# A change to a kernel

A Trainium2 kernel in raw Bass. Each change is traced through the code before it is run; then its result is given, and at the end why.

## The inputs

From the reference program:

~~~python
D_MODEL = 1024
BATCH = 1
SEQ = 256
DEPTH = 1
HG_HEADS = 4
HG_KDIM = 128
HG_VDIM = 128
HG_F = HG_HEADS * HG_KDIM
HG_V = HG_HEADS * HG_VDIM
HG_CHUNK = 64
MLA_HEADS = 8
MLA_NOPE = 64
MLA_ROPE = 32
MLA_VDIM = 64
MLA_QK = MLA_NOPE + MLA_ROPE
MLA_Q_RANK = 256
MLA_KV_RANK = 128
ATTN_BLOCK = 128
ROPE_THETA = 10000.0
N_GROUPS = 8
EXPERTS_PER_GROUP = 8
N_EXPERTS = N_GROUPS * EXPERTS_PER_GROUP
TOP_K = 2
D_EXPERT = 256
MOE_BLOCK = 128
PLE_DIM = 256
EPS = 1e-6
IN_WIDTHS = (HG_F, HG_F, HG_F, HG_V, HG_V, MLA_Q_RANK, MLA_KV_RANK, MLA_ROPE, D_MODEL, D_MODEL)
D_IN = HG_F * 3 + HG_V * 2 + MLA_Q_RANK + MLA_KV_RANK + MLA_ROPE + 2 * D_MODEL
GRID_W = 64
CTX_LEN = 256
CONV_W = 1024
CONV_K = 3
N_HEADS = 16
HEAD_DIM = 64
ATTN_W = N_HEADS * HEAD_DIM
WIN_ROWS_MAX = 8
WIN_COLS = 16
ROPE_BASE = 10000.0
N_BRANCH = 2
IN_SIZES = [CONV_W] * 4 + [ATTN_W] * 4 + [D_MODEL] * N_BRANCH
IN_COLS = sum(IN_SIZES)
K_OFF = 4 * CONV_W + ATTN_W
V_END = 4 * CONV_W + 3 * ATTN_W
def setup_inputs(seed=0):
    out = dict(first_inputs(seed))
    for name, value in second_inputs(seed + 1).items():
        if name != "x":
            out[name + "_2"] = value
    return out
def setup_inputs(seed=0):
    import zlib
    import numpy as np
    out = dict(_drawn_inputs(seed))
    spreads = {}
    factors = {'mla_qa_norm': 3.095,
     'mla_kva_norm': 3.132,
     'q_norm': 4.651,
     'k_norm': 4.314,
     'b_rg': 13.382,
     'b_re': 24.449,
     'conv_b_2': 8.0,
     'rpb_2': 31.596,
     'hg_lb': 3.985,
     'ln_ple': 4.85,
     'b_mod_2': 3.412,
     'post_g_2': 3.894}
    for name, (base, spread) in spreads.items():
        noise = np.random.default_rng([zlib.crc32(name.encode()), seed]).standard_normal(out[name].shape)
        drawn = base * np.exp(spread * noise) if base else spread * noise
        out[name] = __import__('jax').numpy.asarray(drawn.astype(out[name].dtype))
    for name, factor in factors.items():
        out[name] = (out[name] * factor).astype(out[name].dtype)
    return out
~~~

## The kernel

This version passes the check below. Parts that the changes do not touch are left out, as marked.

~~~python
from contextlib import ExitStack
import numpy as np
import concourse.bass as bass
from concourse import mybir
F32 = mybir.dt.float32
I32 = mybir.dt.int32
U8 = mybir.dt.uint8
ALU = mybir.AluOpType
ACT = mybir.ActivationFunctionType
AX_X = mybir.AxisListType.X
P = 128
T = 256
TT = T // P
D = 1024
DK = D // P
# ... lines 16 to 18 left out
MH, NOPE, ROPE, VD = 8, 64, 32, 64
QK = NOPE + ROPE
# ... lines 21 to 24 left out
ROUNDS = (T - NG) // SLOT + NG
# ... lines 26 to 31 left out
RING = 8
# ... lines 33 to 92 left out
def build(nc, a, out):
    with ExitStack() as ctx:
        sems = {}
        def S(name):
            if name not in sems:
                sems[name] = ctx.enter_context(nc.semaphore(name))
            return sems[name]
        def sb(name, shape, dt=F32):
            return ctx.enter_context(nc.sbuf_tensor(name, shape, dt))
        ring = sb("ring", [P, RING, 2048])
        X = sb("X", [P, TT, D])
        HN = sb("HN", [P, TT, D])
# ... lines 105 to 111 left out
        RB = sb("RB", [P, 72])
        RW = sb("RW", [P, DK, 72])
        LNM = sb("LNM", [P, DK])
        PG = sb("PG", [P, D])
        POSI = sb("POSI", [P, TT], I32)
        SM = sb("SM", [P, 1200])
        RT = sb("RT", [P, 16], I32)
        sm_at = [0]
        def small(*shape):
            n = int(np.prod(shape))
            v = SM[:, sm_at[0]:sm_at[0] + n]
            sm_at[0] += n
            if len(shape) == 2:
                v = v.rearrange("p (a b) -> p a b", a=shape[0])
            if len(shape) == 3:
                v = v.rearrange("p (a b c) -> p a b c", a=shape[0], b=shape[1])
            return v
        AR = sb("AR", [P, 25152])
        def area(at, *shape):
            n = int(np.prod(shape))
            assert at + n <= 25152, (at, shape)
            v = AR[:, at:at + n]
            if len(shape) == 2:
                v = v.rearrange("p (a b) -> p a b", a=shape[0])
            if len(shape) == 3:
                v = v.rearrange("p (a b c) -> p a b c", a=shape[0], b=shape[1])
            if len(shape) == 4:
                v = v.rearrange("p (a b c d) -> p a b c d", a=shape[0], b=shape[1], c=shape[2])
            return v
# ... lines 141 to 146 left out
        def over(ap, *shape):
            return ap.to_broadcast([P] + list(shape))
        ident = const("ident")
# ... lines 150 to 157 left out
        M0 = 12288
# ... lines 159 to 163 left out
        QKM = area(M0 + 3648, 2, TT, MH * QK)
# ... lines 165 to 180 left out
        PRAW = area(5120, TT, T)
        PTR = area(5632, 2, T)
# ... lines 183 to 193 left out
        LGT = area(E0 + 5760, TT, 72)
        GEX = area(E0 + 5904, NG, EPG)
        SG = area(E0, 2, TT, T)
# ... lines 197 to 212 left out
        YF = area(E0 + 10256, TT, D)
        MODT = small(16, 2)
        CC = small(DK, 32)
        CSG = small(DK, 2)
        ACOL = small(2, DK)
        LBF = small(8)
        LBR = small(8)
        NHALF = small(32)
# ... lines 221 to 226 stand in the diff
        POSF, KQ, RED = small(2), small(TT, 16), small(TT, 16)
        MX, NMX, SUM, RSM = small(2, 2), small(2, 2), small(2, 2), small(2, 2)
        MX2, NMX2, SUM2, RSM2 = small(2), small(2), small(2), small(2)
        GMX, GEXP, GSM, PGR = small(2), small(TT, 8), small(2), small(2)
        VAL, VMX, GOH = small(TT, 8), small(2), small(TT, 8)
        EL, EL2, M1, M2, O1, O2 = small(TT, 8), small(TT, 8), small(2), small(2), small(TT, 8), small(TT, 8)
# ... lines 233 to 239 left out
        B = [ctx.enter_context(nc.psum_tensor(f"bank{i}", [P, 512], F32)) for i in range(8)]
# ... lines 241 to 281 left out
        NA = len(fills)
# ... lines 283 to 297 left out
        last_result = {f: i for i, (_, f, _, _, _) in enumerate(results)}
        of = {}
# ... lines 300 to 306 left out
        emptied, _n = {}, {"dve": 0, "act": 0}
# ... lines 308 to 313 left out
        def wait_result(eng, i):
            n, v = ready_sem(i)
            eng.wait_ge(S(n), v)
        bank_no = [2 + n % 2 if r[0] in ("kc", "vc") else n % 4 for n, r in enumerate(results)]
        def bank_of(i):
            return B[bank_no[i]]
# ... lines 320 to 328 left out
        NM = len(moe_order)
        M_BASE = NA % RING
        def moe_slot(j):
            return (M_BASE + j) % RING
        slot_sum, slot_after = {}, []
        for _j, _key in enumerate(moe_order):
# ... lines 335 to 340 stand in the diff
            return f % RING if f < NA else c_slot(f)
        def slot_view(f):
            _, k, n = fills[f]
# ... lines 344 to 349 stand in the diff
        block = ctx.enter_context(nc.Block())
        @block.sync
        def _(sp):
            sp.dma_start(X[:], a["x"][0].rearrange("(t p) d -> p t d", p=P)).then_inc(S("x_in"), 16)
            sp.dma_start(CST[:], a["consts"]).then_inc(S("early_in"), 16)
            sp.wait_ge(S("early_in"), EARLY)
            def stream_a():
                for f in range(NA):
                    if f >= RING:
# ... lines 359 to 367 stand in the diff
                else:
                    for w, name in enumerate(("w1", "w3")):
# ... lines 370 to 380 stand in the diff
            with sp.Fori(0, rounds - 1) as r:
                g = sp.value_load(RT[0:1, bass.ds(r + 2, 1)], min_val=0, max_val=NG - 1)
                for j in range(NM):
                    sp.wait_ge(S("moe_used"), r * NM + (NM + j - RING + 1))
                    expert_dma(j, g)
            used = sp.value_load(RT[0:1, 14:15], min_val=4 * NM - RING, max_val=ROUNDS * NM)
            for f in range(NA, NA + NC_):
                if f - NA < RING:
                    sp.wait_ge(S("moe_used"), used + (f - NA + 1))
# ... lines 390 to 398 stand in the diff
            else:
                pe.wait_ge(S(f"arr_c{slot_of(f)}"), 16 * ((f - NA) // RING + 1))
        @block.tensor
        def _(pe):
# ... lines 403 to 424 left out
            def products(name, act):
                for i in of[name]:
                    product(i, act)
            def turn_rows(src, first_bank=4):
                for k in range(DK):
                    for t in range(TT):
                        mm = pe.transpose(B[first_bank + k // 2][:, (k % 2) * T + t * P:(k % 2) * T + t * P + P], src(k, t), ident)
                    if k % 2 == 1:
                        mm.then_inc(S("turned"), 1)
            def cols(tile):
                return lambda k, t: tile[:, t, k * P:k * P + P]
# ... lines 436 to 442 stand in the diff
            products("cq", HT)
# ... lines 444 to 450 stand in the diff
            for t in range(TT):
                mm = pe.transpose(B[5][:, t * P:t * P + P], CK[:, t, 0:P], ident)
            mm.then_inc(S("lat_ps"), 1)
            pe.wait_ge(S("latT"), 1)
            products("uq", CQT)
            products("ukv", CKT.unsqueeze(1))
            pe.wait_ge(S("silu_c"), 1)
            def modulation(i):
# ... lines 459 to 465 left out
                mm.then_inc(S("res_a"), 1)
            def modulation_sum(u):
                pe.wait_ge(S("emptied_act"), emptied[of["mod"][u]][1])
# ... lines 469 to 478 left out
            for i in sorted(of["gate"] + of["mod"]):
# ... lines 480 to 482 left out
                    modulation(i)
                if pending is not None:
# ... lines 485 to 496 stand in the diff
                    pe.wait_ge(S("qkT_even" if h % 2 == 0 else "qkT_odd"), h // 2 - 1)
                for s in range(2):
                    for t in range(TT):
                        mm = pe.transpose(B[4 + h % 4][0:QK, s * T + t * P:s * T + t * P + P],
                                          QKM[:, s, t, h * QK:h * QK + QK], ident)
# ... lines 502 to 566 left out
            for c in range(GH):
                for t in range(TT):
                    mm = pe.transpose(B[4 + c // 2][:, (c % 2) * T + t * P:(c % 2) * T + t * P + P],
                                      OM[:, t, c * P:c * P + P], ident)
            mm.then_inc(S("omT_ps"), 1)
# ... lines 572 to 578 stand in the diff
                                      OO[:, t, c, :], ident)
            mm.then_inc(S("ogT_ps"), 1)
            pe.wait_ge(S("ogT"), 1)
# ... lines 582 to 596 stand in the diff
            for t in range(TT):
                for k in range(DK):
# ... lines 599 to 604 stand in the diff
            pe.matmul(B[5][:, 8:16], ONE, GOH[:, 0, :], start=True, stop=False)
# ... lines 606 to 613 stand in the diff
                pe.wait_ge(S("sel"), at(1, 1))
                if not first:
                    pe.wait_ge(S("moe_x"), r)
                for k in range(DK):
                    for t in range(TT):
                        mm = pe.matmul(B[0][:, k * SLOT:k * SLOT + SLOT], HN[:, t, k * P:k * P + P], SEL[:, t, 0:SLOT],
# ... lines 620 to 627 left out
                def up(p):
# ... lines 629 to 631 left out
                    for half in range(2):
                        js = [moe_index[("up", 2 * p + e, half)] for e in range(2)]
                        for j in js:
                            slot_in(j, r)
# ... lines 636 to 642 stand in the diff
                                    mm.then_inc(S("moe_used"), 1)
                def turn_hidden(p):
                    pe.wait_ge(S("hid"), at(PAIRS, p + 1))
                    for c in range(2):
                        mm = pe.transpose(B[6 + p % 2][:, c * P:c * P + P], HHR[:, p % 2, c * P:c * P + P], ident)
                    mm.then_inc(S("hht_ps"), 1)
                def down(p):
                    pe.wait_ge(S("hht"), at(PAIRS, p + 1))
# ... lines 651 to 657 stand in the diff
                                               HHT[:, p % 2, c, e * SLOT:e * SLOT + SLOT], w[:, c, half * 512:half * 512 + 512],
                                               start=(p == 0 and e == 0 and c == 0),
                                               stop=(p == PAIRS - 1 and e == 1 and c == 1))
                        mm.then_inc(S("moe_used"), 1)
# ... lines 662 to 669 left out
                    for half in range(2):
                        rows = slice(half * SLOT, half * SLOT + SLOT)
                        mm = pe.matmul(B[2 * t + half][:, :], STR[rows, t * P:t * P + P], YY[rows, :], start=True, stop=True)
# ... lines 673 to 690 stand in the diff
                products(name, HT)
            for name in ("q2", "k2"):
                for n, i in enumerate(of[name]):
                    product(i, HT)
                    m = n + (4 if name == "k2" else 0)
                    pe.wait_ge(S("emptied_act"), emptied[i][1])
# ... lines 697 to 702 left out
            for i in of["v2"]:
                pe.wait_ge(S("emptied_" + emptied[i][0]), emptied[i][1])
            products("yconv", YA)
            for i in of["yconv"]:
                pe.wait_ge(S("emptied_" + emptied[i][0]), emptied[i][1])
# ... lines 708 to 749 left out
        def _(act):
# ... lines 751 to 763 left out
            act.dma_start(QKN[:, 0, :], a["q_norm"][0].partition_broadcast(P)).then_inc(S("small_in"), 16)
            act.dma_start(QKN[:, 1, :], a["k_norm"][0].partition_broadcast(P)).then_inc(S("small_in"), 16)
            act.dma_start(ONB[:], a["hg_onorm"][0].partition_broadcast(P)).then_inc(S("small_in"), 16)
            act.dma_start(POSI[:], a["positions"].rearrange("o (t p) -> p (o t)", p=P),
                          allow_slow_non_contiguous=True).then_inc(S("small_in"), 16)
# ... lines 769 to 777 left out
            def sumsq(src, tag):
                for t in range(TT):
                    ins = nc.scalar.activation(HN[:, t, :], src[:, t, :], ACT.Square, accum_out=ss[tag][:, t:t + 1])
                ins.then_inc(S("sumsq"), 1)
            def turned(tag, done, gain):
                for k in range(4, 8):
                    if k % 2 == 0:
                        act.wait_ge(S("turned"), 4 * nth(tag, TURNS) - 3 + k // 2)
                    nc.scalar.activation(HT[:, k, :], B[4 + k // 2][:, (k % 2) * T:(k % 2) * T + T], ACT.Copy,
                                         scale=gain(k)).then_inc(S(done), 1)
# ... lines 788 to 816 left out
            for n, i in enumerate(of["og"]):
                wait_result(act, i)
                nc.scalar.activation(OG[:, :, 256 * n:256 * n + 256], bank_of(i)[:, :].rearrange("p (t c) -> p t c", t=TT),
                                     ACT.Sigmoid).then_inc(S("sig"), 1)
            act.wait_ge(S("emptied_dve"), emptied[of["ckv"][0]][1])
# ... lines 822 to 825 left out
            ins.then_inc(S("sumsq"), 1)
            for n, i in enumerate(of["ukv"]):
                wait_result(act, i)
                nc.scalar.activation(KV[:, :, 256 * n:256 * n + 256], bank_of(i)[:, :].rearrange("p (t c) -> p t c", t=TT),
                                     ACT.Copy).then_inc(S("emptied_act"), 1)
            act.wait_ge(S("emptied_dve"), emptied[of["uq"][-1]][1])
            nc.scalar.activation(SQ[:, 0], QKM[:, 0].rearrange("p t (h d) -> p (t h) d", h=MH), ACT.Square)
            act.wait_ge(S("km"), 1)
            nc.scalar.activation(SQ[:, 1], QKM[:, 1].rearrange("p t (h d) -> p (t h) d", h=MH), ACT.Square)\
              .then_inc(S("sumsq"), 1)
            act.wait_ge(S("masks"), 1)
            for i in sorted(of["gate"] + of["mod"]):
                wait_result(act, i)
                n = of[results[i][0]].index(i)
                if results[i][0] == "gate":
                    nc.scalar.activation(GATE[:, 2 * n:2 * n + 2, :].rearrange("p a t -> p (a t)"), bank_of(i)[:, :],
                                         ACT.Sigmoid).then_inc(S("emptied_act"), 1)
                else:
                    if n >= 2:
                        act.wait_ge(S("mod_sum"), n - 1)
                    nc.scalar.activation(MRW[:, n % 2, :], bank_of(i)[:, 0:256], ACT.Copy).then_inc(S("emptied_act"), 1)
            act.wait_ge(S("fgate"), 1)
            nc.scalar.activation(SF[:, :, :], SF[:, :, :], ACT.Ln).then_inc(S("logf"), 1)
            for h in range(0, MH, 2):
                act.wait_ge(S("qkT_ps"), h + 1)
                nc.scalar.activation(QKT[0:QK, h, :], B[4 + h % 4][0:QK, :], ACT.Copy).then_inc(S("qkT_even"), 1)
            scale = QK ** -0.5
            def context_keys(n):
                i = of["kc"][n]
                wait_result(act, i)
                nc.scalar.activation(HN[:, n // 2, (n % 2) * 512:(n % 2) * 512 + 512], bank_of(i)[:, :], ACT.Copy)\
                  .then_inc(S("emptied_act"), 1)
            def context_values(n):
                i = of["vc"][n]
                wait_result(act, i)
                nc.scalar.activation(VC[:, :, 256 * n:256 * n + 256], bank_of(i)[:, :].rearrange("p (t c) -> p t c", t=TT),
                                     ACT.Copy).then_inc(S("emptied_act"), 1)
# ... lines 863 to 878 left out
            for n, lv in enumerate(LEVELS[:-1]):
# ... lines 880 to 883 left out
                if n == 2:
                    act.wait_ge(S("cum"), 1)
                    act.wait_ge(S("emptied_act"), emptied[of["kc"][-1]][1])
# ... lines 887 to 892 left out
            for c in range(2):
                ins = nc.scalar.activation(OTM[:, 2 * c:2 * c + 2, :].rearrange("p a t -> p (a t)"), B[4 + c][:, :], ACT.Copy)
            ins.then_inc(S("omT"), 1)
            act.wait_ge(S("gla_o"), 1)
            nc.scalar.activation(OSQ, OO.rearrange("p t h v -> p (t h) v"), ACT.Square).then_inc(S("sumsq"), 1)
            act.wait_ge(S("ogT_ps"), 1)
# ... lines 899 to 919 stand in the diff
                act.wait_ge(S("sel_ps"), at(1, 1))
                nc.scalar.activation(STR, B[2][:, 0:T], ACT.Copy).then_inc(S("str"), 1)
                def sigmoid(p):
                    act.wait_ge(S("moe_used"), at(NM, moe_index[("up", 2 * p + 1, 1)] + 1))
                    nc.scalar.activation(SGM[:, p % 2], B[3 + p % 2][:, 0:FE], ACT.Sigmoid).then_inc(S("moe_sig"), 1)
# ... lines 925 to 931 left out
                act.wait_ge(S("moe_used"), at(NM, NM))
                nc.scalar.activation(YY, B[5][:, :], ACT.Copy).then_inc(S("yy"), 1)
            moe_round(0)
            act.wait_ge(S("table"), 1)
            rounds = act.value_load(RT[0:1, 0:1], min_val=4, max_val=ROUNDS)
            with act.Fori(1, rounds) as r:
                moe_round(r)
            act.wait_ge(S("moe_x"), rounds + 0)
            sumsq(X, "ple")
            turned("ple", "pleT_act", lambda k: vec("ln_ple", k))
            for n, i in enumerate(of["ple"]):
# ... lines 943 to 950 stand in the diff
            for n, i in enumerate(of["zb"]):
                wait_result(act, i)
                nc.scalar.activation(ZB[:, 2 * n:2 * n + 2, :].rearrange("p a t -> p (a t)"), bank_of(i)[:, :],
                                     ACT.Sigmoid).then_inc(S("sig2"), 1)
            for name, dst in (("ga", GA), ("gb", GB)):
                for n, i in enumerate(of[name]):
                    wait_result(act, i)
                    nc.scalar.activation(dst[:, 2 * n:2 * n + 2, :].rearrange("p a t -> p (a t)"), bank_of(i)[:, :],
                                         ACT.Sigmoid).then_inc(S("emptied_act"), 1)
            for n, i in enumerate(of["za"]):
                wait_result(act, i)
                nc.scalar.activation(YA[:, 2 * n:2 * n + 2, :].rearrange("p a t -> p (a t)"), bank_of(i)[:, :],
                                     ACT.Sigmoid).then_inc(S("sig2"), 1)
            for n, i in enumerate(of["c"]):
                wait_result(act, i)
                nc.scalar.activation(UC[:, 2 * n:2 * n + 2, 1:T + 1], bank_of(i)[:, :].rearrange("p (a t) -> p a t", a=2),
                                     ACT.Copy).then_inc(S("emptied_act"), 1)
            for m, i in enumerate(of["q2"] + of["k2"]):
# ... lines 969 to 971 left out
                nc.scalar.activation(RAW[:, m % 2, :], bank_of(i)[:, :], ACT.Copy).then_inc(S("emptied_act"), 1)
            act.wait_ge(S("conv"), 8)
            for n, i in enumerate(of["v2"]):
                wait_result(act, i)
                nc.scalar.activation(V2[:, :, 256 * n:256 * n + 256], bank_of(i)[:, :].rearrange("p (t c) -> p t c", t=TT),
                                     ACT.Copy).then_inc(S("emptied_act"), 1)
            act.wait_ge(S("roped"), 8)
            def exp2(n):
# ... lines 980 to 982 left out
                nc.scalar.activation(PR2[:, n % 3, :], B[2 + n % 3][:, :], ACT.Exp, bias=NMX2[:, n % 2:n % 2 + 1],
                                     accum_out=SUM2[:, n % 2:n % 2 + 1]).then_inc(S("na_p"), 1)
            exp2(0)
            for n in range(H2 * TT):
# ... lines 987 to 989 left out
                act.wait_ge(S("na_pT"), n + 1)
                if n >= 8 and n % 4 == 0:
# ... lines 992 to 999 stand in the diff
            x = QKM[:, s].rearrange("p t (h d) -> p (t h) d", h=MH)
            link(ve.tensor_tensor(x, x, over(RSH[:, 16 * s:16 * s + 16].unsqueeze(2), 16, QK), ALU.mult))
            link(ve.tensor_tensor(x, x, over(QKN[:, s:s + 1, :], 16, QK), ALU.mult))
# ... lines 1003 to 1014 left out
        def _(pool):
            def power(dst, src, n, tag):
                pool.wait_ge(S("mean_sq"), nth(tag))
                nc.gpsimd.tensor_tensor(dst, src, NHALF[:, 0:n], ALU.pow).then_inc(S("rms"), 1)
# ... lines 1019 to 1023 left out
            for t in range(TT):
                dst = QKM[:, 1, t].rearrange("p (h d) -> p h d", h=MH)
                if t == 0:
                    pool.wait_ge(S("emptied_act"), emptied[of["ukv"][-1]][1])
                    pool.wait_ge(S("emptied_dve"), emptied[of["ckv"][0]][1])
# ... lines 1029 to 1037 left out
            pool.wait_ge(S("sumsq"), nth("qk"))
            pool.wait_ge(S("rms"), nth("qk"))
            pool.wait_ge(S("small_in"), SMALL)
# ... lines 1041 to 1045 left out
            for n, lv in enumerate(LEVELS[:-1]):
# ... lines 1047 to 1067 left out
                else:
# ... lines 1069 to 1074 left out
                    else:
                        ref = over(blk(bx)[:, :, 4:5], GH * T // 8, 8)
                        nc.gpsimd.tensor_tensor(blk(dq), ref, blk(bx), ALU.subtract)
# ... lines 1078 to 1083 stand in the diff
            def bias_dma(h):
                for t in range(TT):
                    src = bass.AP(a["toeplitz"].tensor, (h * ROWS + 2 * t) * TOEP, [[TOEP, 2], [ROWS, GW], [1, T]])
# ... lines 1087 to 1103 left out
        def _(dve):
            V_ = nc.vector
            links = [0]
            def link(ins):
                links[0] += 1
                ins.then_inc(S("dve_chain"), 1)
                dve.wait_ge(S("dve_chain"), links[0])
            def mean_sq(tag, n):
                v = ss[tag]
                dve.wait_ge(S("sumsq"), nth(tag))
                V_.tensor_scalar(v, v, 1.0 / n, EPS, ALU.mult, ALU.add).then_inc(S("mean_sq"), 1)
            def normalize(src, tag, dst=None):
                mean_sq(tag, D)
                dve.wait_ge(S("rms"), nth(tag))
                for t in range(TT):
                    o = HN[:, t, :] if dst is None else dst(t)
                    i_ = src[:, t, :] if dst is None else src[:, t, :].rearrange("p (q k) -> p k q", k=DK)
                    ins = V_.tensor_scalar(o, i_, rs[tag][:, t:t + 1], None, ALU.mult)
                ins.then_inc(S("normed"), 1)
            def turned(tag, done, gain, ks=range(4), bias=None, first_bank=4):
                for k in ks:
                    if k % 2 == 0:
                        dve.wait_ge(S("turned"), 4 * nth(tag, TURNS) - 3 + k // 2)
                    src = B[first_bank + k // 2][:, (k % 2) * T:(k % 2) * T + T]
                    if bias is None:
                        V_.tensor_scalar(HT[:, k, :], src, gain(k), None, ALU.mult).then_inc(S(done), 1)
                    else:
                        V_.tensor_scalar(HT[:, k, :], src, gain(k), bias(k), ALU.mult, ALU.add).then_inc(S(done), 1)
            def tiles(i):
                return bank_of(i)[:, :].rearrange("p (t c) -> p t c", t=TT)
# ... lines 1134 to 1148 left out
            dve.wait_ge(S("small_in"), SMALL)
            dve.wait_ge(S("small_in"), SMALL)
# ... lines 1151 to 1169 left out
            V_.tensor_copy(CQ[:, :, :], tiles(i)).then_inc(S("emptied_dve"), 1)
            i = of["ckv"][0]
            wait_result(dve, i)
            V_.tensor_copy(CK[:, :, :], tiles(i)[:, :, 0:160]).then_inc(S("emptied_dve"), 1)
            def silu_result(dst, i, sem, n):
                wait_result(dve, i)
                dve.wait_ge(S(sem), n)
                V_.tensor_tensor(dst, dst, bank_of(i)[:, :] if len(dst.shape) == 2 else tiles(i), ALU.mult)\
                  .then_inc(S("emptied_dve"), 1)
# ... lines 1179 to 1181 left out
            dve.wait_ge(S("rms"), nth("ctx"))
            for t in range(TT):
                ins = V_.tensor_scalar(HN[:, t, :], HN[:, t, :], rs["ctx"][:, t:t + 1], None, ALU.mult)
            ins.then_inc(S("normed"), 1)
# ... lines 1186 to 1189 left out
            dve.wait_ge(S("emptied_act"), emptied[of["f"][-1]][1])
# ... lines 1191 to 1197 left out
            dve.wait_ge(S("sumsq"), nth("lat"))
            V_.tensor_scalar(SSL[:, 0:2], SSL[:, 0:2], 1.0 / QR, EPS, ALU.mult, ALU.add)
            V_.tensor_scalar(SSL[:, 2:4], SSL[:, 2:4], 1.0 / KVR, EPS, ALU.mult, ALU.add).then_inc(S("mean_sq"), 1)
            dve.wait_ge(S("rms"), nth("lat"))
# ... lines 1202 to 1204 left out
            ins.then_inc(S("normed"), 1)
# ... lines 1206 to 1209 left out
            for n, i in enumerate(of["uq"]):
                wait_result(dve, i)
                V_.tensor_copy(QKM[:, 0, :, 256 * n:256 * n + 256], tiles(i)).then_inc(S("emptied_dve"), 1)
            dve.wait_ge(S("sumsq"), nth("qk"))
            link(V_.tensor_reduce(SSH, SQ.rearrange("p s a d -> p (s a) d"), AX_X, ALU.add))
            V_.tensor_scalar(SSH, SSH, 1.0 / QK, EPS, ALU.mult, ALU.add).then_inc(S("mean_sq"), 1)
            dve.wait_ge(S("rms"), nth("qk"))
# ... lines 1217 to 1223 stand in the diff
            for u in range(2):
                bs = BGT[:, 512 * u:512 * u + 512]
                ins = V_.tensor_tensor(bs, bs, B[5 + u][:, :], ALU.add)
# ... lines 1227 to 1239 left out
            scale = QK ** -0.5
            def mla_max(h):
# ... lines 1242 to 1245 left out
                V_.tensor_scalar(NMX[:, h % 2, :], MX[:, h % 2, :], -scale, None, ALU.mult).then_inc(S("mla_nmax"), 1)
            mla_max(0)
            for h in range(MH):
# ... lines 1249 to 1253 left out
                V_.tensor_tensor(OM[:, :, h * VD:h * VD + VD], B[h % 2][:, 0:TT * VD].rearrange("p (t v) -> p t v", t=TT),
                                 over(RSM[:, h % 2, :].unsqueeze(2), TT, VD), ALU.mult).then_inc(S("mla_o"), 1)
# ... lines 1256 to 1307 left out
            dve.wait_ge(S("sumsq"), nth("o"))
            link(V_.tensor_reduce(SSO, OSQ, AX_X, ALU.add))
            V_.tensor_scalar(SSO, SSO, 1.0 / GK, EPS, ALU.mult, ALU.add).then_inc(S("mean_sq"), 1)
            dve.wait_ge(S("rms"), nth("o"))
            dve.wait_ge(S("small_in"), SMALL)
# ... lines 1313 to 1316 left out
            V_.tensor_tensor(oo2, oo2, OG.rearrange("p t c -> p (t c)"), ALU.mult).then_inc(S("normed"), 1)
            def pair(base, n):
                return GATE[:, base + 2 * n:base + 2 * n + 2, :].rearrange("p a t -> p (a t)")
            dve.wait_ge(S("emptied_act"), emptied[of["gate"][-1]][1])
            for n, i in enumerate(of["yb"]):
                wait_result(dve, i)
                V_.tensor_tensor(pair(8, n), pair(8, n), bank_of(i)[:, :], ALU.mult).then_inc(S("emptied_dve"), 1)
            for n, i in enumerate(of["ya"]):
                wait_result(dve, i)
                V_.tensor_tensor(pair(0, n), pair(0, n), bank_of(i)[:, :], ALU.mult).then_inc(S("emptied_dve"), 1)
                dve.wait_ge(S("emptied_dve"), emptied[i][1])
                V_.tensor_tensor(pair(0, n), pair(0, n), pair(8, n), ALU.add).then_inc(S("merged"), 1)
            for n, i in enumerate(of["out"]):
# ... lines 1330 to 1344 stand in the diff
                link(V_.tensor_reduce(mx, v, AX_X, ALU.max))
                link(V_.tensor_tensor(VAL, v, over(mx.unsqueeze(2), TT, 8), ALU.is_equal))
                link(V_.tensor_tensor(VAL, VAL, rev, ALU.mult))
                link(V_.tensor_reduce(VMX, VAL, AX_X, ALU.max))
                return V_.tensor_tensor(onehot, VAL, over(VMX.unsqueeze(2), TT, 8), ALU.is_equal)
            first_max(g, GMX, GOH).then_inc(S("group"), 1)
            V_.tensor_tensor(GEXP, g, over(GMX.unsqueeze(2), TT, 8), ALU.subtract).then_inc(S("gdiff"), 1)
# ... lines 1352 to 1396 left out
            def moe_round(r):
# ... lines 1398 to 1426 left out
                ins.then_inc(S("moe_x"), 1)
                dve.wait_ge(S("moe_x"), at(1, 1))
            select()
            moe_round(0)
# ... lines 1431 to 1437 stand in the diff
                link(V_.tensor_tensor(SG[:, n % 2], SG[:, n % 2], PP[:, :, 256 * n:256 * n + 256], ALU.mult))
                xs = X[:, :, 256 * n:256 * n + 256]
                V_.tensor_tensor(xs, xs, SG[:, n % 2], ALU.add).then_inc(S("ple_x"), 1)
            normalize(X, "two")
            turned("two", "twoT", lambda k: ACOL[:, 0, k:k + 1], range(DK), lambda k: MODT[:, k, 0:1])
# ... lines 1443 to 1446 left out
            def two(tile, n):
# ... lines 1448 to 1450 left out
            for n, i in enumerate(of["b"]):
                wait_result(dve, i)
                dve.wait_ge(S("emptied_dve"), emptied[of["za"][n]][1])
                V_.tensor_tensor(two(YA, n), two(YA, n), bank_of(i)[:, :], ALU.mult).then_inc(S("emptied_dve"), 1)
            for n, i in enumerate(of["xin"]):
                wait_result(dve, i)
                dve.wait_ge(S("emptied_act"), emptied[of["c"][n]][1])
                u = UC[:, 2 * n:2 * n + 2, 1:T + 1]
                V_.tensor_tensor(u, u, bank_of(i)[:, :].rearrange("p (a t) -> p a t", a=2), ALU.mult)\
                  .then_inc(S("emptied_dve"), 1)
            dve.wait_ge(S("emptied_dve"), emptied[of["xin"][-1]][1])
# ... lines 1462 to 1469 left out
            for m in range(8):
                conv_chunk(m).then_inc(S("conv"), 1)
                s = 1.0 if m >= 4 else HD ** -0.5
                dst = two(QT2 if m < 4 else KT2, m % 4)
# ... lines 1474 to 1481 left out
                if m >= 4:
                    V_.tensor_tensor(dst, dst, RTM[:, m % 2, :], ALU.add).then_inc(S("roped"), 1)
                else:
                    link(V_.tensor_tensor(dst, dst, RTM[:, m % 2, :], ALU.add))
                    V_.tensor_scalar(dst, dst, s, None, ALU.mult).then_inc(S("roped"), 1)
            for n, i in enumerate(of["yconv"]):
                wait_result(dve, i)
                V_.tensor_tensor(two(GA, n), two(GA, n), bank_of(i)[:, :], ALU.mult).then_inc(S("emptied_dve"), 1)
# ... lines 1490 to 1509 left out
            for n, i in enumerate(of["yattn"]):
                wait_result(dve, i)
                V_.tensor_tensor(two(GB, n), two(GB, n), bank_of(i)[:, :], ALU.mult).then_inc(S("emptied_dve"), 1)
                dve.wait_ge(S("emptied_dve"), emptied[i][1])
# ... lines 1514 to 1526 stand in the diff
          "w_in_2", "conv_w_2", "conv_b_2", "w_out_conv_2", "w_out_attn_2", "w_o_2"]
def kernel(**inputs):
# ... lines 1529 to 1546 left out
~~~

## The check

Each version is built for the chip and then run in the instruction-level simulator with its race detector on. The run must end, and the outputs must be finite and agree with the reference within bounds. A version can fail by a data race, a semaphore race, a deadlock, NaN or inf, wrong values, a read of memory that it has not written, or a refusal by the build. The simulator fills memory that was never written with NaN and refuses most reads of bytes that still belong to an earlier tile.

## Change 1, to the kernel above

~~~diff
--- before.py
+++ after.py
@@ -221,6 +221,7 @@
         ss = {n: small(2) for n in ("x", "hm", "ctx", "ple", "two", "y")}
         rs = {n: small(2) for n in ss}
         SSL, RSL = small(4), small(4)
+        SSY = small(TT, 4)
         SSH, RSH = small(32), small(32)
         SSO, RSO = small(8), small(8)
         ANG, CS, SN = small(TT, 16), small(TT, 16), small(TT, 16)
@@ -335,6 +336,9 @@
             _s = moe_slot(_j)
             slot_sum[_s] = slot_sum.get(_s, 0) + (32 if _key[0] == "up" else 16)
             slot_after.append(slot_sum[_s])
+        AHEAD = 5
+        ahead = area(M0, AHEAD, 2048)
+        missing = {moe_slot(j): slot_after[j] for j in range(AHEAD)}
         def c_slot(f):
             return (M_BASE + f - NA) % RING
         def slot_of(f):
@@ -344,6 +348,7 @@
             return ring[:, slot_of(f), 0:k * n].rearrange("p (k n) -> p k n", k=k)
         EARLY, SMALL = 16 * 12, 16 * 11
         NORMS = ["x", "ctx", "lat", "qk", "o", "hm", "ple", "two", "y"]
+        NORMED = [n for n in NORMS if n not in ("ple", "y")]
         TURNS = ["x", "ctx", "hm", "ple", "two"]
         def nth(tag, seq=NORMS):
             return seq.index(tag) + 1
@@ -359,9 +364,11 @@
                         sp.wait_ge(S("res_a"), last_result[f - RING] + 1)
                     sp.dma_start(slot_view(f), fills[f][0]).then_inc(S(f"arr_a{slot_of(f)}"), 16)
             stream_a()
-            def expert_dma(j, g):
+            def expert_dma(j, g, beside=False):
                 kind, e, half = moe_order[j]
                 dst, arrived = ring[:, moe_slot(j), :], S(f"arr_m{moe_slot(j)}")
+                if beside:
+                    dst, arrived = ahead[:, j, :], S("arr_ahead")
                 if kind == "down":
                     src = a["w2"][0, bass.ds(g * EPG + e, 1), :, :].rearrange("o (c p) n -> p (o c) n", p=P)
                     sp.dma_start(dst.rearrange("p (c n) -> p c n", c=2), src).then_inc(arrived, 16)
@@ -370,11 +377,15 @@
                         src = a[name][0, bass.ds(g * EPG + e, 1), :, :].rearrange("o (p k) n -> p (o k) n", p=P)
                         sp.dma_start(dst.rearrange("p (k n) -> p k n", k=DK // 2)[:, :, w * FE:w * FE + FE],
                                      src[:, half * DK // 2:(half + 1) * DK // 2, :]).then_inc(arrived, 16)
-            for j in range(NM):
-                if j < RING:
-                    sp.wait_ge(S("res_a"), last_result[NA - RING + j] + 1)
+            for j in [RING] + list(range(AHEAD)) + list(range(RING + 1, RING + AHEAD)) + list(range(AHEAD, RING)):
+                if j < AHEAD:
+                    sp.wait_ge(S("res_a"), of["ya"][-1] + 1)
+                    expert_dma(j, 0, beside=True)
                 else:
-                    sp.wait_ge(S("moe_used"), j - RING + 1)
+                    sp.wait_ge(S("res_a"), last_result[NA - RING + j % RING] + 1)
+                    expert_dma(j, 0)
+            for j in range(RING + AHEAD, NM):
+                sp.wait_ge(S("moe_used"), j - RING + 1)
                 expert_dma(j, 0)
             sp.wait_ge(S("table"), 1)
             rounds = sp.value_load(RT[0:1, 0:1], min_val=4, max_val=ROUNDS)
@@ -390,9 +401,10 @@
                 else:
                     sp.wait_ge(S("res_c"), last_result[f - RING] - NRA + 1)
                 sp.dma_start(slot_view(f), fills[f][0]).then_inc(S(f"arr_c{slot_of(f)}"), 16)
-            sp.wait_ge(S("final"), 2)
-            sp.dma_start(out[0].rearrange("(t p) d -> p t d", p=P), HN[:]).then_inc(S("stored"), 16)
-            sp.wait_ge(S("stored"), 16)
+            for t in range(TT):
+                sp.wait_ge(S("final"), t + 1)
+                sp.dma_start(out[0, t * P:t * P + P, :], HN[:, t, :]).then_inc(S("stored"), 16)
+            sp.wait_ge(S("stored"), 16 * TT)
         def wait_slot(pe, f):
             if f < NA:
                 pe.wait_ge(S(f"arr_a{slot_of(f)}"), 16 * (f // RING + 1))
@@ -436,7 +448,7 @@
             pe.wait_ge(S("early_in"), EARLY)
             pe.wait_ge(S("early_in"), EARLY)
             pe.transpose(B[0][:, 0:NVEC], VROW[0:NVEC, :], ident[0:NVEC, 0:NVEC]).then_inc(S("vec_ps"), 1)
-            pe.wait_ge(S("normed"), nth("x"))
+            pe.wait_ge(S("normed"), nth("x", NORMED))
             turn_rows(cols(HN))
             pe.wait_ge(S("hT_dve"), 4)
             pe.wait_ge(S("hT_act"), 4)
@@ -444,7 +456,7 @@
             products("ckv", HT)
             for name in ("f", "q", "v", "og"):
                 products(name, HT)
-            pe.wait_ge(S("normed"), nth("lat"))
+            pe.wait_ge(S("normed"), nth("lat", NORMED))
             for c in range(2):
                 for t in range(TT):
                     pe.transpose(B[4][:, c * T + t * P:c * T + t * P + P], CQ[:, t, c * P:c * P + P], ident)
@@ -485,12 +497,12 @@
                     modulation_sum(pending)
                 pending = of["mod"].index(i) if results[i][0] == "mod" else None
             modulation_sum(pending) if pending is not None else None
-            pe.wait_ge(S("normed"), nth("ctx"))
+            pe.wait_ge(S("normed"), nth("ctx", NORMED))
             for i in sorted(of["gate"] + of["mod"])[-4:]:
                 pe.wait_ge(S("emptied_" + emptied[i][0]), emptied[i][1])
             turn_rows(cols(HN), 0)
             pe.wait_ge(S("mod_in"), 1)
-            pe.wait_ge(S("normed"), nth("qk"))
+            pe.wait_ge(S("normed"), nth("qk", NORMED))
             pe.wait_ge(S("qk_pool"), 1)
             for h in range(MH):
                 if h >= 4:
@@ -572,7 +584,7 @@
             pe.wait_ge(S("omT"), 1)
             pe.wait_ge(S("gla_o"), 1)
             products("yb", OTM)
-            pe.wait_ge(S("normed"), nth("o"))
+            pe.wait_ge(S("normed"), nth("o", NORMED))
             for c in range(GH):
                 for t in range(TT):
                     mm = pe.transpose(B[6 + c // 2][:, (c % 2) * T + t * P:(c % 2) * T + t * P + P],
@@ -582,15 +594,8 @@
             products("ya", OTG)
             pe.wait_ge(S("merged"), 4)
             products("out", GATE[:, 0:8, :])
-            pe.wait_ge(S("p_in"), 16)
-            for c in range(2):
-                for t in range(TT):
-                    mm = pe.transpose(B[4][:, c * T + t * P:c * T + t * P + P], PRAW[:, t, c * P:c * P + P], ident)
-            mm.then_inc(S("pT_ps"), 1)
-            pe.wait_ge(S("pT"), 1)
-            products("pp", PTR)
-            pe.wait_ge(S("normed"), nth("hm"))
-            turn_rows(cols(HN))
+            pe.wait_ge(S("emptied_dve"), emptied[of["out"][-1]][1])
+            turn_rows(lambda k, t: X[:, t, :].rearrange("p (q k) -> p k q", k=DK)[:, k, :])
             pe.wait_ge(S("rT_dve"), 4)
             pe.wait_ge(S("rT_act"), 4)
             pe.wait_ge(S("small_in"), SMALL)
@@ -599,6 +604,11 @@
                     mm = pe.matmul(B[4][:, t * 72:t * 72 + 72], HT[:, k, t * P:t * P + P], RW[:, k, :],
                                    start=(k == 0), stop=(k == DK - 1))
             mm.then_inc(S("logits_ps"), 1)
+            pe.wait_ge(S("p_in"), 16)
+            for c in range(2):
+                for t in range(TT):
+                    mm = pe.transpose(B[6][:, c * T + t * P:c * T + t * P + P], PRAW[:, t, c * P:c * P + P], ident)
+            mm.then_inc(S("pT_ps"), 1)
             pe.wait_ge(S("group"), 1)
             U, ONE = const("ustrict"), const("ones")[:, 0:P]
             pe.matmul(B[5][:, 0:8], U, GOH[:, 0, :], start=True, stop=True)
@@ -606,8 +616,17 @@
             pe.matmul(B[5][:, 8:16], U, GOH[:, 1, :], start=False, stop=True)
             pe.matmul(B[5][:, 16:24], ONE, GOH[:, 0, :], start=True, stop=False)
             pe.matmul(B[5][:, 16:24], ONE, GOH[:, 1, :], start=False, stop=True).then_inc(S("rank_ps"), 1)
+            pe.wait_ge(S("pT"), 1)
+            products("pp", PTR)
             def slot_in(j, r):
-                pe.wait_ge(S(f"arr_m{moe_slot(j)}"), r * slot_sum[moe_slot(j)] + slot_after[j])
+                if isinstance(r, int) and j < AHEAD:
+                    pe.wait_ge(S("arr_ahead"), 32 * AHEAD)
+                else:
+                    n = moe_slot(j)
+                    pe.wait_ge(S(f"arr_m{n}"), r * slot_sum[n] + (slot_after[j] - missing.get(n, 0)))
+            def expert_weights(j, r, k):
+                w = ahead[:, j, :] if isinstance(r, int) and j < AHEAD else ring[:, moe_slot(j), :]
+                return w.rearrange("p (k n) -> p k n", k=k)
             def moe_round(r, first=False):
                 def at(n, k):
                     return r * n + k
@@ -636,7 +655,7 @@
                         for k in range(DK // 2):
                             kk = half * DK // 2 + k
                             for e in range(2):
-                                w = ring[:, moe_slot(js[e]), :].rearrange("p (k n) -> p k n", k=DK // 2)
+                                w = expert_weights(js[e], r, DK // 2)
                                 mm = pe.matmul(bank[e * SLOT:e * SLOT + SLOT, :], XG[:, kk, :], w[:, k, :],
                                                start=(kk == 0), stop=(kk == DK - 1))
                                 if k == DK // 2 - 1:
@@ -651,7 +670,7 @@
                     for e in range(2):
                         j = moe_index[("down", 2 * p + e, 0)]
                         slot_in(j, r)
-                        w = ring[:, moe_slot(j), :].rearrange("p (c n) -> p c n", c=2)
+                        w = expert_weights(j, r, 2)
                         for c in range(2):
                             for half in range(2):
                                 mm = pe.matmul(B[5][half * SLOT:half * SLOT + SLOT, :],
@@ -673,18 +692,19 @@
                 mm.then_inc(S("scat_ps"), 1)
             for i in range(NRA - 4, NRA):
                 pe.wait_ge(S("emptied_" + emptied[i][0]), emptied[i][1])
+            pe.wait_ge(S("normed"), nth("hm", NORMED))
             moe_round(0, first=True)
             pe.wait_ge(S("table"), 1)
             rounds = pe.value_load(RT[0:1, 0:1], min_val=4, max_val=ROUNDS)
             with pe.Fori(1, rounds) as r:
                 moe_round(r)
-            pe.wait_ge(S("normed"), nth("ple"))
-            turn_rows(cols(HN))
+            pe.wait_ge(S("moe_x"), rounds + 0)
+            turn_rows(cols(X))
             pe.wait_ge(S("pleT_dve"), 4)
             pe.wait_ge(S("pleT_act"), 4)
             for i in of["ple"]:
                 product(i, HT, first=True)
-            pe.wait_ge(S("normed"), nth("two"))
+            pe.wait_ge(S("normed"), nth("two", NORMED))
             turn_rows(cols(HN))
             pe.wait_ge(S("twoT"), 8)
             for name in ("zb", "ga", "gb", "za", "b", "c", "xin"):
@@ -899,21 +919,27 @@
             for c in range(2):
                 ins = nc.scalar.activation(OTG[:, 2 * c:2 * c + 2, :].rearrange("p a t -> p (a t)"), B[6 + c][:, :], ACT.Copy)
             ins.then_inc(S("ogT"), 1)
-            act.wait_ge(S("normed"), nth("o"))
+            act.wait_ge(S("normed"), nth("o", NORMED))
             act.dma_start(PRAW[:], a["p"][0, 0].rearrange("(t p) d -> p t d", p=P)).then_inc(S("p_in"), 16)
             act.wait_ge(S("kc_in"), 16)
             act.wait_ge(S("emptied_dve"), emptied[of["out"][-1]][1])
             sumsq(X, "hm")
-            for n, i in enumerate(of["pp"]):
+            act.wait_ge(S("small_in"), SMALL)
+            turned("hm", "rT_act", lambda k: LNM[:, k:k + 1])
+            act.wait_ge(S("pT_ps"), 1)
+            nc.scalar.activation(PTR.rearrange("p a t -> p (a t)"), B[6][:, :], ACT.Copy).then_inc(S("pT"), 1)
+            def embedding(n):
+                i = of["pp"][n]
                 wait_result(act, i)
                 nc.scalar.activation(PP[:, :, 256 * n:256 * n + 256], bank_of(i)[:, :].rearrange("p (t c) -> p t c", t=TT),
                                      ACT.Copy).then_inc(S("emptied_act"), 1)
-            act.wait_ge(S("small_in"), SMALL)
-            turned("hm", "rT_act", lambda k: LNM[:, k:k + 1])
             act.wait_ge(S("gdiff"), 1)
             nc.scalar.activation(GEXP, GEXP, ACT.Exp).then_inc(S("gexp"), 1)
+            embedding(0)
             act.wait_ge(S("ediff"), 1)
             nc.scalar.activation(E2W, DLT, ACT.Exp).then_inc(S("eexp"), 1)
+            for n in range(1, 4):
+                embedding(n)
             def moe_round(r):
                 def at(n, k):
                     return r * n + k
@@ -943,8 +969,12 @@
                 wait_result(act, i)
                 if n >= 2:
                     act.wait_ge(S("ple_x"), n - 1)
-                nc.scalar.activation(SG[:, n % 2].rearrange("p t c -> p (t c)"), bank_of(i)[:, :], ACT.Sigmoid)\
-                  .then_inc(S("emptied_act"), 1)
+                if n == 0:
+                    act.wait_ge(S("rms"), nth("ple"))
+                for t in range(TT):
+                    ins = nc.scalar.activation(SG[:, n % 2, t, :], bank_of(i)[:, t * 256:t * 256 + 256], ACT.Sigmoid,
+                                               scale=rs["ple"][:, t:t + 1])
+                ins.then_inc(S("emptied_act"), 1)
             act.wait_ge(S("ple_x"), 4)
             act.wait_ge(S("turned"), 4 * nth("ple", TURNS))
             sumsq(X, "two")
@@ -992,8 +1022,12 @@
                     act.wait_ge(S("na_pv"), n // 4 - 1)
                 nc.scalar.activation(PT2[(h // 2) % 2][:, h % 2, :, t * P:t * P + P],
                                      B[5 + n % 2][:, :].rearrange("p (k q) -> p k q", k=4), ACT.Copy).then_inc(S("na_pt"), 1)
-            act.wait_ge(S("emptied_dve"), emptied[of["wo"][-1]][1])
-            sumsq(YF, "y")
+            for n, i in enumerate(of["wo"]):
+                wait_result(act, i)
+                for t in range(TT):
+                    ins = nc.scalar.activation(HN[:, t, 0:256], bank_of(i)[:, t * 256:t * 256 + 256], ACT.Square,
+                                               accum_out=SSY[:, t, n:n + 1])
+            ins.then_inc(S("sumsq"), 1)
         M_TMP_K = area(M0, 4, TT, MH * 16)
         M_TMP_Q = area(M0 + 6720, 4, TT, MH * 16)
         def norm_rope(ve, link, s, tmp):
@@ -1078,6 +1112,12 @@
                         nc.gpsimd.tensor_tensor(blk(dk), blk(bx), ref, ALU.subtract).then_inc(S("gla_dec"), 1)
             power(RSO, SSO, 8, "o")
             power(rs["hm"], ss["hm"], 2, "hm")
+            pool.wait_ge(S("rms"), nth("hm"))
+            for t in range(TT):
+                ins = nc.gpsimd.tensor_tensor(HN[:, t, :].rearrange("p (k q) -> p k q", k=DK),
+                                              X[:, t, :].rearrange("p (q k) -> p k q", k=DK),
+                                              over(rs["hm"][:, t:t + 1].unsqueeze(2), DK, P), ALU.mult)
+            ins.then_inc(S("normed"), 1)
             power(rs["ple"], ss["ple"], 2, "ple")
             power(rs["two"], ss["two"], 2, "two")
             pool.wait_ge(S("conv"), 8)
@@ -1217,7 +1257,7 @@
             dve.wait_ge(S("small_in"), SMALL)
             dve.wait_ge(S("sincos"), 1)
             norm_rope(V_, link, 0, M_TMP_Q).then_inc(S("normed"), 1)
-            dve.wait_ge(S("normed"), nth("qk"))
+            dve.wait_ge(S("normed"), nth("qk", NORMED))
             dve.wait_ge(S("mod_sum"), 12)
             V_.tensor_tensor(MODT, B[7][:, 0:32].rearrange("p (a b) -> p a b", a=16),
                              over(vec("b_mod_2", 0, 16).unsqueeze(2), 16, 2), ALU.add)
@@ -1330,15 +1370,16 @@
                 wait_result(dve, i)
                 xs = X[:, :, 256 * n:256 * n + 256]
                 V_.tensor_tensor(xs, xs, tiles(i), ALU.add).then_inc(S("emptied_dve"), 1)
-            dve.wait_ge(S("pT_ps"), 1)
-            V_.tensor_copy(PTR.rearrange("p a t -> p (a t)"), B[4][:, :]).then_inc(S("pT"), 1)
-            normalize(X, "hm", lambda t: HN[:, t, :].rearrange("p (k q) -> p k q", k=DK))
+            mean_sq("hm", D)
             dve.wait_ge(S("small_in"), SMALL)
             turned("hm", "rT_dve", lambda k: LNM[:, k:k + 1])
             dve.wait_ge(S("logits_ps"), 1)
             dve.wait_ge(S("small_in"), SMALL)
-            link(V_.tensor_tensor(LGT, B[4][:, 0:144].rearrange("p (t c) -> p t c", t=TT), over(RB[:].unsqueeze(1), TT, 72),
-                                  ALU.add))
+            dve.wait_ge(S("rms"), nth("hm"))
+            for t in range(TT):
+                ins = V_.scalar_tensor_tensor(out=LGT[:, t, :], in0=B[4][:, 72 * t:72 * t + 72], scalar=rs["hm"][:, t:t + 1],
+                                              in1=RB[:], op0=ALU.mult, op1=ALU.add)
+            link(ins)
             g = LGT[:, :, 0:8]
             rev = over(const("rev8").unsqueeze(1), TT, 8)
             def first_max(v, mx, onehot):
@@ -1431,7 +1472,7 @@
             rounds = dve.value_load(RT[0:1, 0:1], min_val=4, max_val=ROUNDS)
             with dve.Fori(1, rounds) as r:
                 moe_round(r)
-            normalize(X, "ple")
+            mean_sq("ple", D)
             turned("ple", "pleT_dve", lambda k: vec("ln_ple", k))
             for n, i in enumerate(of["ple"]):
                 dve.wait_ge(S("emptied_act"), emptied[i][1])
@@ -1514,13 +1555,17 @@
                 V_.tensor_tensor(two(GA, n), two(GA, n), two(GB, n), ALU.add).then_inc(S("merged2"), 1)
             for n, i in enumerate(of["wo"]):
                 wait_result(dve, i)
-                V_.tensor_copy(YF[:, :, 256 * n:256 * n + 256], tiles(i)).then_inc(S("emptied_dve"), 1)
+                V_.tensor_tensor(YF[:, :, 256 * n:256 * n + 256], tiles(i),
+                                 over(PG[:, 256 * n:256 * n + 256].unsqueeze(1), TT, 256), ALU.mult)\
+                  .then_inc(S("emptied_dve"), 1)
+            dve.wait_ge(S("sumsq"), nth("y"))
+            link(V_.tensor_reduce(ss["y"], SSY, AX_X, ALU.add))
             mean_sq("y", D)
+            dve.wait_ge(S("emptied_dve"), emptied[of["wo"][-1]][1])
             dve.wait_ge(S("rms"), nth("y"))
             for t in range(TT):
-                link(V_.scalar_tensor_tensor(out=YF[:, t, :], in0=YF[:, t, :], scalar=rs["y"][:, t:t + 1], in1=PG[:],
-                                             op0=ALU.mult, op1=ALU.mult))
-                V_.tensor_tensor(HN[:, t, :], YF[:, t, :], X[:, t, :], ALU.add).then_inc(S("final"), 1)
+                V_.scalar_tensor_tensor(out=HN[:, t, :], in0=YF[:, t, :], scalar=rs["y"][:, t:t + 1], in1=X[:, t, :],
+                                        op0=ALU.mult, op1=ALU.add).then_inc(S("final"), 1)
 _NAMES = ["x", "p", "positions", "ln_mix", "w_in", "hg_lb", "hg_onorm", "w_oA", "mla_qa_norm", "mla_kva_norm", "w_uq",
           "w_ukv", "q_norm", "k_norm", "w_oB", "w_out", "ln_moe", "w_rg", "b_rg", "w_re", "b_re", "w1", "w3", "w2",
           "ln_ple", "w_ple_gate", "w_ple_proj", "c_2", "ctx_2", "c_ctx_2", "w_mod_2", "b_mod_2", "pre_g_2", "post_g_2",
~~~

### Trace

1. The hunks in order.
- `SSY = small(TT, 4)`: 8 more columns of `SM`.
- `ahead = area(M0, 5, 2048)`: `AR` 12288 to 22528; `missing`.
- `NORMED`: x1, ctx2, lat3, qk4, o5, hm6, two7.
- SP: fills j<5 of round 0 go to `ahead` on `arr_ahead`; new issue order; the store is split per t on `stored`.
- PE: `normed` waits renumbered; `X` transposed directly for hm and ple; p transposes move to `B[6]`; `pp` follows `rank_ps`; `slot_in`, `expert_weights`; new `normed` wait before `moe_round(0)`.
- ACT: takes the `PTR` copy; `embedding(n)` moved later; sigmoid scaled by `rs["ple"]`; `wo` banks squared into `HN` and `SSY`.
- Pool: writes `HN` for hm, increments `normed`.
- DVE: `mean_sq` replaces two `normalize` calls; logits scaled; `PG` folded into `YF`; final write of `HN`.

2. Space. `area` asserts 22528 ≤ 25152, which holds. The `SM` total cannot be formed because some `small` calls are left out; growth is 8 columns.

3. `normed` counts. DVE increments for x, ctx, lat, qk, o reach 5; Pool brings 6; `normalize(X, "two")` brings 7. Pool's increment follows `power(..., "hm")`, which waits on DVE's `mean_sq` 6, issued after the o increment that PE already awaited before `ya` and `out`. The `two` increment follows the MoE, which waits for 6. The order is fixed.

4. Ring arrivals. The order is j = 8, 0..4, 9..12, 5, 6, 7, then 13 onward. Fills 8..12 take the slots of 0..4 and wait `last_result[NA - RING + j % RING] + 1`, the result that frees that slot. For j=13 the wait is `moe_used` ≥ 6, the use of fill 5 in the same slot. For j=16 it is ≥ 9, the use of fill 8. In `slot_in`, take the slot of j=0 with an up fill (32): round 0, j=8 waits `slot_after[8] - 32`; round 1, j=0 waits `slot_sum + 32 - 32`, and the total then is (`slot_sum` − 32) + 32. These agree.

5. Does `arr_ahead` reach `32 * AHEAD` = 160? Only if the first five entries of `moe_order` are all "up" (two DMAs each). One `up(p)` uses four fills, so a fifth up needs `up(1)` before `down(0)`. The two-deep `B[3 + p % 2]` fits such a pipeline, but `moe_order` is left out. The wait is for the full total, so partial counts cannot meet it early.

6. Does `ahead` overwrite live data? It waits for `res_a` of the last `ya` product. `QKM` at M0+3648 is finished by then. The offsets of `GATE`, `OTG`, `PP`, and the value of `E0` are left out, so overlap with those cannot be tested. `PRAW` (5120) and `PTR` (5632) lie below M0. Their mutual relation is unchanged: `PTR` is written after `pT_ps`.

7. hm transposes. PE waits `emptied_dve` of the last `out`, so `X` is complete; ACT's `sumsq` only reads `X`. Banks 4..7 were last read by `omT` and `ogT` copies, both awaited by PE. Logits become rs·(X·gain·W) + `RB`, equal to the old form; the permuted view matches the old `dst` view. `rs["hm"]` is covered by `dve.wait_ge(S("rms"), nth("hm"))`. One PSUM input and a pointer scalar are legal.

8. `B[6]` for p. It held k=4,5, read by ACT and covered by `rT_act` ≥ 4. ACT's copy waits `pT_ps`; PE waits `pT`. DVE meanwhile reads `B[4]`, PE writes `B[5]`: different banks.

9. `pp` and deadlock. `group` and `gdiff` need only the logits. `embedding(0)` needs `pp` 0, which follows `rank_ps` and `pT`, both reachable. The four `pp` results use four banks, so `embedding(1..3)` after `ediff` does not block them. The `emptied_act` sequence keeps its order, and the `NRA - 4` waits cover banks 0..3 before the MoE. No cycle appears.

10. Pool's `HN` write. ACT's junk squares precede `sumsq` 6, then `mean_sq` 6, then `rms` 6, which Pool awaits on itself. PE reads `HN` after `normed` 6. DVE's MoE update of `X` follows PE's round, hence Pool's read. All operands are in SBUF.

11. ple. PE waits `moe_x` ≥ rounds, then reads `X`; DVE rewrites `X` only after `emptied_act` of results that follow those transposes. The old `normed` wait also implied that DVE had drained banks 0..3 in the last round; `moe_x` gives the same. `rs["ple"]` is awaited at n=0. For `two`, `sumsq(X, "two")` writes `HN` after `ple_x` 4, which chains back through `rms` to the earlier `sumsq`. Ordered.

12. The `wo` banks. ACT runs `wait_result(act, i)` then squares `bank_of(i)[:, t*256:...]`. DVE runs `wait_result(dve, i)` then multiplies `tiles(i)`, which is the whole of `bank_of(i)`. Both wait on the same PE result and on nothing from each other. For n=0 both are released by one increment and read one bank over all 128 partitions; n=1..3 repeat this. DVE's wait on `sumsq` 9 comes only after its loop, and ACT's old `emptied_dve` wait was removed. The Trainium skill, "PSUM — Partial Sum Buffer", states that two engines on one bank and quadrant at once collide, a ScalarE read against a VectorE read included, and that colliding readers get wrong data. No printed line separates the two reads: this is a PSUM bank conflict.

13. Neighbours on ACT in the same loop. Trips n=0..3 all write `HN[:, t, 0:256]` with no semaphore between them; only the last instruction increments `sumsq`. Trip n, t=0 and trip n+1, t=0 are separated by one instruction and a wait on PE alone. That is a same-engine rewrite of junk bytes in queue order, with no completion wait: a second, weaker candidate. Bank reuse is no issue for four results in four banks with `wo` last.

14. The tail. `SSY` has all 8 columns written before `sumsq` 9; the reduce is linked before `mean_sq`, whose repeated wait is already met. `YF` is covered by the self-wait on `emptied_dve`; the final `HN` write follows `sumsq` 9. The value (Y·PG)·rs + X matches. Both stores add to `stored`, and the wait is for the full 32.

15. Weighing. The counts in steps 3, 4, 9 close. Steps 5 and 6 depend on lines left out and give no verdict; a "down" among the first five would hang earlier. The printed fault is step 12: unordered ACT and DVE reads of each `wo` bank, unordered on every schedule, with step 13 behind it in the same class. The forecast is a failure by a PSUM bank conflict at the first `wo` result, with some chance that the detector does not count a read against a read.

Verdict before the run: it fails with a data race (chance of passing: 30 in 100).

### Result

The version failed with a data race.

~~~text
PsumBankConflict: PSUM bank conflict (core 0): Activation READ(bank3) and the earlier DVE READ(bank3) both use PSUM bank 3, partitions 0-31, and nothing orders them: the earlier instruction is DVE instruction #644 and engine Activation is only synchronized with DVE instructions through #643.
Prior Instruction I-5593 : DVE TensorTensor wait:S[res_c]>=53 out=[dt.float32@AR_set+13328:[[25152, 128], [1024, 2], [1, 256]]] in=[dt.float32@bank3_set:[[512, 128], [1, 512]], dt.float32@PG_set:[[1024, 128], [0, 2], [1, 256]]] op=AluOpType.mult  update:S[emptied_dve]++1
Current Instruction I-4307 : ACT Activation wait:S[res_c]>=53 out=[dt.float32@HN_set:[[2048, 128], [1, 256]], dt.float32@SM_set+400:[[1200, 128], [1, 1]]] in=[dt.float32@bank3_set:[[512, 128], [1, 256]], 0, 1, 0] func=ActivationFunctionType.Square 
~~~

## Trying a fix

Step 12's fault: DVE #644, I-5593, and Activation I-4307 both read bank 3 after `res_c` ≥ 53, with ACT ordered only through #643. Each ACT trip needs its own result's `emptied_dve` count. Separate `HN` columns also close step 13's rewrite.

~~~diff
--- before.py
+++ after.py
@@ -1025,6 +1025,7 @@
             for n, i in enumerate(of["wo"]):
                 wait_result(act, i)
-                for t in range(TT):
-                    ins = nc.scalar.activation(HN[:, t, 0:256], bank_of(i)[:, t * 256:t * 256 + 256], ACT.Square,
+                act.wait_ge(S("emptied_dve"), emptied[i][1])
+                for t in range(TT):
+                    ins = nc.scalar.activation(HN[:, t, 256 * n:256 * n + 256], bank_of(i)[:, t * 256:t * 256 + 256], ACT.Square,
                                                accum_out=SSY[:, t, n:n + 1])
             ins.then_inc(S("sumsq"), 1)
~~~

Each `wo` multiply increments `emptied_dve` on completion, so ACT's squares now follow DVE's read of the same bank. DVE awaits `sumsq` only after issuing all four multiplies, so no cycle forms. The squares fill columns 0 to 1023 of `HN`, which the former `sumsq(YF, "y")` also used, and the final write still follows `sumsq` 9. The left-out lines and a fault in the tail, not yet reached, are the remaining risk. Chance of passing: 86 in 100.

The patched version passed the check.

The run confirms the added wait: the patched version passed, though it was not run on a chip. The fault is cured, since ACT now reads each `wo` bank after DVE's multiply on it has completed. The patch gives up ACT and DVE reading one `wo` bank over the same partitions at once, which the bank rule forbids anyway. The split of the `HN` columns was not tested alone, so its need is not proven. `wait_result(act, i)` is now redundant.

## Why change 1 failed

The rule comes from the Trainium skill, "PSUM — Partial Sum Buffer": two engines may not use one bank and 32-partition quadrant at once. Before the change only DVE read the `wo` results in PSUM; ACT squared `YF` in SBUF, behind `act.wait_ge(S("emptied_dve"), emptied[of["wo"][-1]][1])`.

On a chip, overlapping reads raise `PSUM_COLLISION` (status 1004) and mostly return wrong data, by that page; not run on hardware.

The trace in hindsight. Step 12 decided it. The result settles step 15's doubt: the detector counts a read against a read. The run reached `wo`, after the MoE, so step 5's doubt about `arr_ahead` reaching 160 is closed; step 6's overlap of `ahead` raised nothing in the patched version's simulator run. Step 13's repeated writes to `HN[:, t, 0:256]` are absent from the patched version; whether they fail alone is not run. Steps 2, 5 and 6 rested on left-out lines, as did step 13's "`wo` last" and the four banks for `pp` in step 9.

To carry over. When a change moves a reader from an SBUF copy to the PSUM bank itself, list every engine that reads or writes that bank in the same 32-partition quadrants and check that semaphores order any two of them against each other; a shared wait on the matmul's completion does not order ScalarE and VectorE against each other.
